# A change to a kernel

A Trainium2 kernel in Tile. Each change is traced through the code before it is run; then its result is given, and at the end why.

## The inputs

From the reference program:

~~~python
D_MODEL = 2048
BATCH = 1
SEQ = 512
DEPTH = 1
N_META = 16
ATTN_WIDTH = D_MODEL // 2
CONV_WIDTH = D_MODEL - ATTN_WIDTH
HEAD_DIM = 128
N_ATTN_HEADS = ATTN_WIDTH // HEAD_DIM
CONV_K = 3
D_FF = -(-(8 * D_MODEL) // (3 * 256)) * 256
Q_BLOCK = 128
IN_COLS = 3 * ATTN_WIDTH + 3 * CONV_WIDTH
EPS = 1e-6
kernel_name = "hymba_stickbreak_shortconv_swiglu"
_drawn_inputs = setup_inputs
def setup_inputs(seed: int = 0) -> dict:
    key = jax.random.key(seed)
    ks = jax.random.split(key, 16)
    f32 = jnp.float32
    def gain(k, shape):
        return 1.0 + 0.02 * jax.random.normal(k, shape, f32)
    return {
        "x": jax.random.normal(ks[0], (BATCH, SEQ, D_MODEL), f32),
        "meta_tokens": jax.random.normal(ks[1], (N_META, D_MODEL), f32),
        "g_mix": gain(ks[2], (DEPTH, D_MODEL)),
        "w_in": jax.random.normal(ks[3], (DEPTH, D_MODEL, IN_COLS), f32) * D_MODEL ** -0.5,
        "g_q": gain(ks[4], (DEPTH, HEAD_DIM)),
        "g_k": gain(ks[5], (DEPTH, HEAD_DIM)),
        "conv_w": jax.random.normal(ks[6], (DEPTH, CONV_K, CONV_WIDTH), f32) * CONV_K ** -0.5,
        "g_attn_out": gain(ks[7], (DEPTH, ATTN_WIDTH)),
        "g_conv_out": gain(ks[8], (DEPTH, CONV_WIDTH)),
        "w_out": jax.random.normal(ks[9], (DEPTH, D_MODEL, D_MODEL), f32) * D_MODEL ** -0.5,
        "g_ffn": gain(ks[10], (DEPTH, D_MODEL)),
        "w_gate": jax.random.normal(ks[11], (DEPTH, D_MODEL, D_FF), f32) * D_MODEL ** -0.5,
        "w_up": jax.random.normal(ks[12], (DEPTH, D_MODEL, D_FF), f32) * D_MODEL ** -0.5,
        "w_down": jax.random.normal(ks[13], (DEPTH, D_FF, D_MODEL), f32) * D_FF ** -0.5,
    }
def setup_inputs(seed=0):
    import zlib
    import numpy as np
    out = dict(_drawn_inputs(seed))
    spreads = {}
    factors = {'g_q': 8.0, 'g_k': 8.0, 'g_attn_out': 5.297, 'g_conv_out': 5.618, 'g_ffn': 5.113}
    for name, (base, spread) in spreads.items():
        noise = np.random.default_rng([zlib.crc32(name.encode()), seed]).standard_normal(out[name].shape)
        drawn = base * np.exp(spread * noise) if base else spread * noise
        out[name] = __import__('jax').numpy.asarray(drawn.astype(out[name].dtype))
    for name, factor in factors.items():
        out[name] = (out[name] * factor).astype(out[name].dtype)
    return out
~~~

## The kernel

This version passes the check below.

~~~python
import math
from contextlib import ExitStack
import concourse.bass as bass
import concourse.tile as tile
from concourse import mybir
from concourse.masks import make_identity
from concourse._compat import with_exitstack
F32 = mybir.dt.float32
F32R = mybir.dt.float32r
AF = mybir.ActivationFunctionType
ALU = mybir.AluOpType
PSUM = bass.MemoryType.PSUM
P = 128
D = 2048
SEQ = 512
META = 16
L = META + SEQ
HEADS = 8
FF = 5632
KT = D // P
FT = FF // P
CHUNKS = (4, 6, 6, 6)
T2 = SEQ // 2
EPS = 1e-6
Q0 = [0, 112, 240, 368, 496]
@with_exitstack
def hybrid_layer(ctx: ExitStack, tc: tile.TileContext, xT, w_in, w_out, w_gu, w_down, vecs, out):
    nc = tc.nc
    ve, sc, gp, pe = nc.vector, nc.scalar, nc.gpsimd, nc.tensor
    def open_pool(name, bufs=1, **kw):
        return tc.alloc_tile_pool(name=name, bufs=bufs, reuse_waits="tile", **kw)
    keep = ctx.enter_context(tc.tile_pool(name="keep", bufs=1))
    npool = open_pool("npool", side="right")
    wpool = open_pool("wpool", side="right")
    const = open_pool("const", side="right")
    tmp = open_pool("tmp", side="right")
    pp = open_pool("pp", 2, space=PSUM)
    sm = open_pool("sm", 4, space=PSUM)
    n_tmp = [0]
    def t512(cols=SEQ, tag="t", bufs=6):
        n_tmp[0] += 1
        return tmp.tile([P, cols], F32, tag=tag, bufs=bufs, name=f"tmp{n_tmp[0]}")
    def small(name):
        return sm.tile([P, 512], F32, tag="sm", name=name)
    vec = keep.tile([P, 75], F32, name="vec")
    gp.dma_start(vec, vecs)
    sc.preload_act_table_set("natural_log_exp_and_others")
    g_mix, g_ffn = vec[:, 0:16], vec[:, 16:32]
    g_att, g_cnv = vec[:, 32:40], vec[:, 40:48]
    g_q, g_k = vec[:, 48:49], vec[:, 49:50]
    cw = vec[:, 50:74]
    ones = const.tile([P, P], F32, name="ones")
    ve.memset(ones, 1.0)
    one = const.tile([P, 1], F32, name="one")
    ve.memset(one, 1.0)
    warm = small("warm")
    for i in range(10):
        pe.matmul(warm[:, :P], ones, ones, start=True, stop=True)
    ident = const.tile([P, P], F32, name="ident")
    make_identity(nc, ident)
    later = const.tile([P, P], F32, name="later")
    gp.affine_select(
        out=later, in_=ones, pattern=[[-1, P]], compare_op=ALU.is_gt, fill=0.0, base=0,
        channel_multiplier=1,
    )
    carry = const.tile([P, P], F32R, name="carry")
    ve.tensor_copy(carry, later)
    ve.tensor_copy(carry[0:1, :], ones[0:1, :])
    ones_r = keep.tile([P, P], F32R, name="ones_r")
    ve.tensor_copy(ones_r, ones)
    later_r = const.tile([P, P], F32R, name="later_r")
    ve.tensor_copy(later_r, later)
    gq_s = const.tile([P, 1], F32, name="gq_s")
    ve.tensor_scalar(gq_s, g_q, 1.0 / math.sqrt(P), None, ALU.mult)
    stream = []
    OUT_TILES = [k + 8 * half for k in range(8) for half in (1, 0)]
    def plan_w(src, n):
        stream.append((src, n))
    FIRST = ((0, 2), (2, 4), (4, 8), (8, 12), (12, 16))
    for a, b in FIRST:
        for c in (8, 0):
            plan_w(w_in[c, a // 8][:, (a % 8) * P : (a % 8 + b - a) * P], b - a)
    for j in range(HEADS):
        for c in (8 + j, j, 16 + j)[0 if j else 2 :]:
            for b in range(2):
                plan_w(w_in[c, b], 8)
    for j in range(HEADS):
        for c in (32 + j, 40 + j, 24 + j):
            for b in range(2):
                plan_w(w_in[c, b], 8)
    for b in range(2):
        plan_w(w_out[OUT_TILES[0], b], 8)
    raws, ready, taken = [], [], [0]
    SUB, AHEAD = 4, 4
    subs = [(i, a, min(a + SUB, n)) for i, (_, n) in enumerate(stream) for a in range(0, n, SUB)]
    def load_raw(pool=wpool, cols=8 * P, **kw):
        i = len(raws)
        src, n = stream[i]
        raws.append(pool.tile([P, cols], F32, name=f"raw{i}", **kw))
        tc.keep_in_program_order(nc.sync.dma_start(raws[i][:, : n * P], src))
    def prepare():
        i, a, b = subs[len(ready)]
        with tc.high_priority():
            if i == len(raws):
                load_raw(tag="raw", bufs=2)
            raw, c = raws[i][:, a * P : b * P], (b - a) * P
            hi = wpool.tile([P, SUB * P], F32R, tag="whi", bufs=AHEAD + 1, name=f"whi{i}_{a}")
            lo = wpool.tile([P, SUB * P], F32R, tag="wlo", bufs=AHEAD + 1, name=f"wlo{i}_{a}")
            sc.copy(hi[:, :c], raw)
            ve.tensor_tensor(lo[:, :c], raw, hi[:, :c].bitcast(F32), ALU.subtract)
        ready.append((hi, lo, b - a))
    def next_w():
        i = taken[0]
        taken[0] += 1
        while len(ready) < min(len(subs), i + 1 + AHEAD):
            prepare()
        hi, lo, n = ready[i]
        return [(hi[:, k * P : (k + 1) * P], lo[:, k * P : (k + 1) * P]) for k in range(n)]
    waiting = []
    def after(k_tiles, work):
        waiting.append([k_tiles, work])
    def tick():
        for w in waiting:
            w[0] -= 1
        while any(w[0] <= 0 for w in waiting):
            w = next(w for w in waiting if w[0] <= 0)
            waiting.remove(w)
            w[1]()
    def product_steps(parts, acts, n):
        k, last = 0, n - 1
        while k <= last:
            for wh, wl in next_w():
                ah, al = acts[k]
                for ps, a, b in parts:
                    pe.matmul(ps, wh, ah[:, a:b], start=k == 0, stop=False)
                for ps, a, b in parts:
                    pe.matmul(ps, wh, al[:, a:b], start=False, stop=False)
                for ps, a, b in parts:
                    pe.matmul(ps, wl, ah[:, a:b], start=False, stop=k == last)
                k += 1
                tick()
            yield
    def product(parts, acts):
        for _ in product_steps(parts, acts, len(acts)):
            pass
    def split(hi, lo, src, eng=ve):
        sc.copy(hi, src)
        eng.tensor_tensor(lo, src, hi.bitcast(F32), ALU.subtract)
    def rsqrt(dst, v, n, y=None, t=None, eng=ve):
        y = t512(n, "r", 3) if y is None else y
        t = t512(n, "r", 3) if t is None else t
        sc.activation(y[:, :n], v, AF.Ln)
        sc.activation(y[:, :n], y[:, :n], AF.Exp, scale=-0.5)
        eng.tensor_tensor(t[:, :n], y[:, :n], y[:, :n], ALU.mult)
        eng.tensor_tensor(t[:, :n], t[:, :n], v, ALU.mult)
        eng.tensor_scalar(t[:, :n], t[:, :n], -0.5, 1.5, ALU.mult, ALU.add)
        eng.tensor_tensor(dst, y[:, :n], t[:, :n], ALU.mult)
    def square_sum(acc, src, first, s=None):
        if first:
            sc.activation(acc, src, AF.Square)
        else:
            s = t512(src.shape[-1], "r", 3)[:, : src.shape[-1]] if s is None else s
            sc.activation(s, src, AF.Square)
            gp.tensor_tensor(acc, acc, s, ALU.add)
    oapool = open_pool("oapool")
    rpool = open_pool("rpool", side="right")
    xpool = open_pool("xpool", KT, side="right")
    raw_first = open_pool("raw_first", side="right")
    H = L // 2
    n_hl = []
    accs = [rpool.tile([P, L], F32, name=f"acc_x{i}") for i in range(2)]
    acc = accs[0]
    ms, r, eps_r2, r2 = accs[1], rpool.tile([P, L], F32, name="r"), accs[1], acc
    def x_scale():
        ve.tensor_tensor(acc, acc, accs[1], ALU.add)
        for a in (0, H):
            ps = small(f"ssx{a}")
            pe.matmul(ps[:, :H], ones, acc[:, a : a + H], start=True, stop=True)
            ve.tensor_scalar(ms[:, a : a + H], ps[:, :H], 1.0 / D, EPS, ALU.mult, ALU.add)
        rsqrt(r, ms, L)
        gp.tensor_scalar(eps_r2, ms, EPS, 0.0, ALU.mult, ALU.add)
        gp.tensor_tensor(r2, r, r, ALU.mult)
    xts = []
    def load_x(k):
        xts.append(xpool.tile([P, L], F32, tag="xt", name=f"xt{k}"))
        nc.sync.dma_start(xts[k], xT[k])
    def split_x(k):
        nh = npool.tile([P, L], F32R, tag=f"nh{k}", name=f"nh{k}")
        nl = npool.tile([P, L], F32R, tag=f"nl{k}", name=f"nl{k}")
        g = g_mix[:, k : k + 1]
        sc.activation(nh, xts[k], AF.Copy, scale=g)
        ve.scalar_tensor_tensor(nl, xts[k], g, nh.bitcast(F32), ALU.mult, ALU.subtract)
        n_hl.append((nh, nl))
    def square_x(k):
        if k < 2:
            sc.activation(accs[k], xts[k], AF.Square)
        else:
            s = t512(L, "r", 3)
            sc.activation(s, xts[k], AF.Square)
            ve.tensor_tensor(accs[k % 2], accs[k % 2], s, ALU.add)
    def halves(ps, n):
        return ps[:, :, :n]
    def two(t):
        return t.rearrange("p (a b) -> p a b", a=2)
    def read_qk(ps, g, cols):
        raw = t512(L, "e", 2)[:, :cols]
        s = t512(L, "e2", 2)[:, :cols]
        raw_v, s_v = (raw, s) if cols == SEQ else (two(raw), two(s))
        sc.activation(s_v, ps, AF.Square)
        sc.activation(raw_v, ps, AF.Copy, scale=g)
        return raw, s, cols
    pk0 = pp.tile([P, 2, 512], F32, tag="pp", name="pk0")
    pq0 = pp.tile([P, 2, 512], F32, tag="pp", name="pq0")
    steps = [
        product_steps([(pk0[:, 0, :H], 0, H), (pk0[:, 1, :H], H, L)], n_hl, KT),
        product_steps([(pq0[:, 0, :], META, L)], n_hl, KT),
    ]
    for a, b in FIRST:
        for i in range(2):
            load_raw(raw_first, (b - a) * P)
            if a == i == 0:
                load_x(0)
        for k in range(max(a, 1), b):
            load_x(k)
    for a, b in FIRST:
        for k in range(a, b):
            split_x(k)
        for step in steps:
            next(step)
    read_k0, read_q0 = read_qk(halves(pk0, H), g_k, L), read_qk(pq0[:, 0, :], gq_s, SEQ)
    for k in range(KT):
        square_x(k)
    after(14, x_scale)
    raw_first.release()
    xpool.release()
    apool = open_pool("apool", side="right")
    kns = [apool.tile([P, 640], F32, name=f"kn{i}") for i in range(1)]
    for t in kns:
        gp.memset(t[:, L:640], 0.0)
    oapool.tile([P, 48], F32, name="pad_oa")
    acc_c = oapool.tile([P, SEQ], F32, name="acc_c")
    acc_a = oapool.tile([P, SEQ], F32, name="acc_a")
    def o_slots(pool, name):
        t = pool.tile([P, 2 * HEADS * SEQ], F32R, name=name)
        return t.rearrange("p (h a t) -> p h a t", h=HEADS, a=2)
    oa_all = o_slots(oapool, "oa")
    oa = []
    def qk_norm(read, dst, parts_of, name):
        raw, s, cols = read
        sh = apool.tile([P, L], F32R, tag="sh", name=f"sh_{name}")[:, :cols]
        sl = apool.tile([P, L], F32R, tag="sl", name=f"sl_{name}")[:, :cols]
        cuts = [(0, cols)] if cols == SEQ else [(0, H), (H, L)]
        split(sh, sl, s)
        def finish():
            v = t512(L, "v", 2)[:, :cols]
            for a, b in cuts:
                q = small(f"ss_{name}{a}")[:, : b - a]
                pe.matmul(q, ones_r, sh[:, a:b], start=True, stop=False)
                pe.matmul(q, ones_r, sl[:, a:b], start=False, stop=True)
                ve.scalar_tensor_tensor(
                    v[:, a:b], q, 1.0 / P, eps_r2[:, L - cols + a : L - cols + b], ALU.mult, ALU.add
                )
            y = t512(L, "e2", 2)[:, :cols]
            rsqrt(y, v, cols)
            ve.tensor_tensor(dst, raw, y, ALU.mult)
            hi, lo, n = parts_of
            split(hi, lo, dst[:, :n])
        return finish
    SEG = [(0, 512), (512, 912), (912, 1344)]
    def head(h):
        if h:
            pk = pp.tile([P, 2, 512], F32, tag="pp", name=f"pk{h}")
            product([(pk[:, 0, :H], 0, H), (pk[:, 1, :H], H, L)], n_hl)
        read = read_qk(halves(pk, H), g_k, L) if h else read_k0
        kn = kns[0]
        kh = apool.tile([P, 384], F32R, tag="kh", name=f"kh{h}")
        kl = apool.tile([P, 384], F32R, tag="kl", name=f"kl{h}")
        after(8 if h else 17, qk_norm(read, kn[:, :L], (kh, kl, 384), f"k{h}"))
        if h:
            pq = pp.tile([P, 2, 512], F32, tag="pp", name=f"pq{h}")
            product([(pq[:, 0, :], META, L)], n_hl)
        read = read_qk(pq[:, 0, :], gq_s, SEQ) if h else read_q0
        qn = apool.tile([P, SEQ], F32, tag="qn", name=f"qn{h}")
        qh = apool.tile([P, SEQ], F32R, tag="qh", name=f"qh{h}")
        ql = apool.tile([P, SEQ], F32R, tag="ql", name=f"ql{h}")
        after(9 if h else 21, qk_norm(read, qn, (qh, ql, SEQ), f"q{h}"))
        pv = pp.tile([P, 2, 512], F32, tag="pp", name=f"pv{h}")
        product([(pv[:, 0, :H], 0, H), (pv[:, 1, :H], H, L)], n_hl)
        vt = t512(L, "e", 2)
        ve.tensor_tensor(two(vt[:, :L]), halves(pv, H), two(r), ALU.mult)
        after(6 if h else 15, lambda: attend(h, kn, kh, kl, qn, qh, ql, vt))
    def attend(h, kn, kh, kl, qn, qh, ql, vt):
        ta, tb = small(f"va{h}"), small(f"vb{h}")
        for b in range(4):
            pe.transpose(ta[:, b * P : (b + 1) * P], vt[:, b * P : (b + 1) * P], ident)
        pe.transpose(tb[:16, :P], vt[:, 512:L], ident)
        vh = apool.tile([P, 384], F32R, tag="vh", name=f"vh{h}")
        vl = apool.tile([P, 384], F32R, tag="vl", name=f"vl{h}")
        v32 = apool.tile([P, 256], F32, tag="v32", name=f"v32{h}")
        split(vh, vl, ta[:, :384])
        ve.tensor_copy(v32[:, :P], ta[:, 384:512])
        ve.tensor_copy(v32[:16, P:], tb[:16, :P])
        zs = []
        for b in range(3):
            z = small(f"z{h}_{b}")
            kk, q0 = slice(b * P, (b + 1) * P), Q0[b]
            n = SEQ - q0
            pe.matmul(z[:, :n], kh[:, kk], qh[:, q0:], start=True, stop=False)
            pe.matmul(z[:, :n], kh[:, kk], ql[:, q0:], start=False, stop=False)
            pe.matmul(z[:, :n], kl[:, kk], qh[:, q0:], start=False, stop=True)
            zs.append(z)
        z = zs[2]
        pe.matmul(z[:, 272:416], kn[:, 384:512], qn[:, 368:], start=True, stop=True)
        pe.matmul(z[:, 416:432], kn[:, 512:640], qn[:, 496:], start=True, stop=True)
        lw = apool.tile([P, 1344], F32, tag="lw", name=f"lw{h}")
        sp = apool.tile([P, 1344], F32, tag="sp", name=f"sp{h}")
        lb = apool.tile([P, 1344], F32, tag="lb", name=f"lb{h}")
        def causal(t, s):
            regions = {0: [(0, 112, 16)], 1: [(0, P, 0)], 2: [(0, P, 0), (272, 400, 0), (416, 432, 0)]}
            for a, b, base in regions[s]:
                v = t[:, SEG[s][0] + a : SEG[s][0] + b]
                gp.affine_select(
                    out=v, in_=v, pattern=[[1, b - a]], compare_op=ALU.is_gt, fill=0.0,
                    base=base, channel_multiplier=-1,
                )
        hl, ws = [None] * 3, [None] * 3
        for s in (2, 1, 0):
            a, b = SEG[s]
            z = zs[s][:, : b - a]
            sc.activation(lw[:, a:b], z, AF.Abs)
            sc.activation(lw[:, a:b], lw[:, a:b], AF.Exp, scale=-1.0)
            sc.activation(lw[:, a:b], lw[:, a:b], AF.Ln, bias=one[:, 0:1])
            ve.scalar_tensor_tensor(sp[:, a:b], z, 0.0, lw[:, a:b], ALU.max, ALU.add)
            ve.scalar_tensor_tensor(lb[:, a:b], z, 0.0, lw[:, a:b], ALU.min, ALU.subtract)
            causal(sp, s)
            th = apool.tile([P, b - a], F32R, tag=f"th{s}", name=f"sph{h}_{s}")
            tl = apool.tile([P, b - a], F32R, tag=f"tl{s}", name=f"spl{h}_{s}")
            split(th, tl, sp[:, a:b])
            hl[s] = (th, tl)
            if s == 2:
                late = lw[:, a : a + 288]
                ve.tensor_copy(late[:, :P], sp[:, 1184:1312])
                ve.tensor_tensor(late[:, P:144], sp[:, 1312:1328], sp[:, 1328:1344], ALU.add)
                gp.memset(late[:, 144:272], 0.0)
                ve.tensor_copy(late[:, 272:], sp[:, 1328:1344])
                bh = apool.tile([P, 288], F32R, tag="bh", name=f"bh{h}")
                bl = apool.tile([P, 288], F32R, tag="bl", name=f"bl{h}")
                split(bh, bl, late)
            else:
                gp.memset(lw[0:1, a : a + Q0[s + 1] - Q0[s]], 0.0)
        def sums(s):
            a, b = SEG[s]
            th, tl = hl[s]
            c = small(f"c{h}_{s}")
            if s == 2:
                pe.matmul(c[:, :432], later_r, th, start=True, stop=False)
                pe.matmul(c[:, :432], later_r, tl, start=False, stop=False)
                pe.matmul(c[:, P:416], ones_r, bh, start=False, stop=False)
                pe.matmul(c[:, P:416], ones_r, bl, start=False, stop=True)
            else:
                pe.matmul(c[:, : b - a], carry, th, start=True, stop=False)
                pe.matmul(c[:, : b - a], carry, tl, start=False, stop=True)
            if s:
                n, (a0, b0) = SEQ - Q0[s], SEG[s - 1]
                th, tl = hl[s - 1]
                ve.tensor_tensor(lw[0:1, b0 - n : b0], c[0:1, :n], sp[0:1, a : a + n], ALU.add)
                split(th[0:1, :], tl[0:1, :], lw[0:1, a0:b0])
                after(6, lambda: sums(s - 1))
            ve.tensor_tensor(lb[:, a:b], lb[:, a:b], c[:, : b - a], ALU.subtract)
            sc.activation(lw[:, a:b], lb[:, a:b], AF.Exp)
            causal(lw, s)
            n = (512, 400, 272)[s]
            th = apool.tile([P, b - a], F32R, tag=f"th{s}", name=f"wh{h}_{s}")
            tl = apool.tile([P, b - a], F32R, tag=f"tl{s}", name=f"wl{h}_{s}")
            split(th[:, :n], tl[:, :n], lw[:, a : a + n])
            ws[s] = (th[:, :n], tl[:, :n])
            if s == 0:
                after(11, lambda: mix(ws))
        def mix(ws):
            o = small(f"o{h}")
            for b in range(3):
                kk, q0 = slice(b * P, (b + 1) * P), Q0[b]
                th, tl = ws[b]
                pe.matmul(o[:, q0:], vh[:, kk], th, start=b == 0, stop=False)
                pe.matmul(o[:, q0:], vh[:, kk], tl, start=False, stop=False)
                pe.matmul(o[:, q0:], vl[:, kk], th, start=False, stop=False)
            pe.matmul(o[:, Q0[3] :], v32[:, :P], lw[:, 1184:1328], start=False, stop=False)
            pe.matmul(o[:, Q0[4] :], v32[:16, P:], lw[:16, 1328:1344], start=False, stop=True)
            g = g_att[:, h : h + 1]
            oh, ol = oa_all[:, h, 0], oa_all[:, h, 1]
            sc.activation(oh, o, AF.Copy, scale=g)
            ve.scalar_tensor_tensor(ol, o, g, oh.bitcast(F32), ALU.mult, ALU.subtract)
            square_sum(acc_a, o, h == 0)
            oa.append((oh, ol))
        after(14, lambda: sums(2))
    for h in range(HEADS):
        head(h)
    def token_scale(acc, dst, count, name, work, eng=ve):
        sh, sl, v, y, t = work
        split(sh, sl, acc, eng)
        ps = small(f"ss_{name}")
        pe.matmul(ps, ones_r, sh, start=True, stop=False)
        pe.matmul(ps, ones_r, sl, start=False, stop=True)
        ve.tensor_scalar(v, ps, 1.0 / count, EPS, ALU.mult, ALU.add)
        rsqrt(dst, v, SEQ, y, t, eng)
    def scale_a():
        sh, sl = (tmp.tile([P, SEQ], F32R, tag=t, bufs=2, name=f"{t}_a") for t in ("e", "e2"))
        token_scale(acc_a, acc_a, 1024, "a", (sh, sl, t512(SEQ, "v", 2)[:, :SEQ], None, None))
    C0, CH = 12, (L - 12) // 2
    oc = []
    for j in range(HEADS):
        pc = pp.tile([P, 2, 512], F32, tag="pp", name=f"pc{j}")
        product([(pc[:, 0, :CH], C0, C0 + CH), (pc[:, 1, :CH], C0 + CH, L)], n_hl)
        cu = t512(2 * CH, "e", 2)[:, : 2 * CH]
        ve.tensor_tensor(two(cu), halves(pc, CH), two(r2[:, C0:]), ALU.mult)
        pu = pp.tile([P, 2, 512], F32, tag="pp", name=f"pu{j}")
        product([(pu[:, 0, :CH], C0, C0 + CH), (pu[:, 1, :CH], C0 + CH, L)], n_hl)
        ve.tensor_tensor(two(cu), halves(pu, CH), two(cu), ALU.mult)
        y = t512(SEQ, "e2", 2)[:, :SEQ]
        sc.activation(y, cu[:, 2 : 2 + SEQ], AF.Copy, scale=cw[:, 3 * j : 3 * j + 1])
        for t in (1, 2):
            ve.scalar_tensor_tensor(
                y, cu[:, 2 + t : 2 + t + SEQ], cw[:, 3 * j + t : 3 * j + t + 1], y, ALU.mult, ALU.add
            )
        pb = pp.tile([P, 2, 512], F32, tag="pp", name=f"pb{j}")
        product([(pb[:, 0, :], META, L)], n_hl)
        gb = t512(SEQ, "v", 2)[:, :SEQ]
        ve.tensor_tensor(gb, pb[:, 0, :], r[:, META:], ALU.mult)
        gp.tensor_tensor(y, y, gb, ALU.mult)
        g = g_cnv[:, j : j + 1]
        if j == 0:
            assert not waiting
            after(10, scale_a)
            apool.release()
            ocpool = open_pool("ocpool")
            oc_all = o_slots(ocpool, "oc")
        oh, ol = oc_all[:, j, 0], oc_all[:, j, 1]
        sc.activation(oh, y, AF.Copy, scale=g)
        ve.scalar_tensor_tensor(ol, y, g, oh.bitcast(F32), ALU.mult, ALU.subtract)
        square_sum(acc_c, y, j == 0)
        oc.append((oh, ol))
    ps_out = [pp.tile([P, 2, 512], F32, tag="pp", name="po0")]
    product([(ps_out[0][:, 0, :], 0, SEQ)], oa)
    product([(ps_out[0][:, 1, :], 0, SEQ)], oc)
    assert not waiting and len(ready) == taken[0] == len(subs)
    rpool.release()
    tmp.release()
    const.release()
    wpool.release()
    npool.release()
    hpool = open_pool("hpool", side="right")
    sw = open_pool("sw", side="right")
    acc_h = hpool.tile([P, SEQ], F32, name="acc_h")
    hpool.tile([P, 24], F32, name="pad_h")
    pairs = []
    def gate_up(f):
        return 8, [w_gu[n, f, k] for k in range(2) for n in range(2)]
    def two_down(j, n):
        return 2 * n, [
            w_down[4 * j + m : 4 * j + m + 3 : 2, k, :, : n * P].rearrange("t p c -> p t c") for k in range(2) for m in range(2)
        ]
    for f in range(FT):
        pairs.append(gate_up(f))
    k0 = CHUNKS[0]
    for j in range(KT // 4):
        pairs.append(two_down(j, k0))
    for n in CHUNKS[1:]:
        for j in range(KT // 2):
            pairs.append((n, [w_down[2 * j + m, k][:, k0 * P : (k0 + n) * P] for k in range(2) for m in range(2)]))
        k0 += n
    quads, sums, split_w, used = {}, {}, [], [0]
    S_AHEAD = 2
    ORDER = ("21", "11", "12", "22")
    WIDE = 2 * KT - 2
    def load_quad(i, q):
        if i < len(pairs):
            n, srcs = pairs[i]
            quads[i, q] = sw.tile([P, 8 * P], F32, tag=f"b{q}", name=f"b{q}_{i}")[:, : n * P]
            src, dst = srcs[("11", "12", "21", "22").index(q)], quads[i, q]
            if len(src.shape) == 3:
                dst = dst.rearrange("p (t c) -> p t c", t=2)
            nc.sync.dma_start(dst, src)
    wide = []
    def load_wide():
        i = len(wide)
        q = ORDER[(i + 2) % 4]
        if i < WIDE:
            wide.append(sw.tile([P, 8 * P], F32, tag=f"b{q}", name=f"wide{i}"))
            nc.sync.dma_start(wide[i], w_out[OUT_TILES[1 + i // 2], i % 2])
        else:
            wide.append(None)
            load_quad(0, q)
    def split_quad(src, n):
        t = sw.tile([P, 2, 8 * P], F32R, tag="s", bufs=S_AHEAD + 1, name=f"s{len(split_w)}")
        hi, lo = (t[:, i, : n * P] for i in range(2))
        sc.copy(hi, src)
        ve.tensor_tensor(lo, src, hi.bitcast(F32), ALU.subtract)
        split_w.append((hi, lo))
    def add_quads(i, name, a, b):
        n = pairs[i][0]
        sums[name] = sw.tile([P, 8 * P], F32, tag="sum", bufs=2, name=f"{name}_{i}")[:, : n * P]
        ve.tensor_tensor(sums[name], a, b, ALU.add)
    def add_t3(i, b):
        add_quads(i, "t3", b["12"], b["22"])
        load_quad(i + 1, "12")
    def add_last(i, b):
        ve.tensor_tensor(sums["t2"], sums["t2"], b["21"], ALU.add)
        load_quad(i + 1, "21")
    FIRST_ORDER = (5, 0, 1, 2, 3, 4, 6)
    def prepare_pair():
        if len(split_w) < WIDE:
            with tc.high_priority():
                split_quad(wide[len(split_w)], 8)
                load_wide()
            return
        i, s = divmod(len(split_w) - WIDE, 7)
        if i == len(pairs):
            return
        n = pairs[i][0]
        if i == 0:
            s = FIRST_ORDER[s]
        with tc.high_priority():
            b = {q: quads[i, q] for q in ("11", "12", "21", "22") if (i, q) in quads}
            if s == 0:
                split_quad(b["11"], n)
                add_quads(i, "t1", b["11"], b["12"])
                load_quad(i + 1, "11")
            elif s == 1:
                split_quad(sums["t1"], n)
                sums["t2"] = sums["t1"]
                ve.tensor_tensor(sums["t2"], sums["t2"], b["22"], ALU.add)
                if i:
                    add_t3(i, b)
            elif s == 2:
                split_quad(sums["t2"], n)
                if not i:
                    add_t3(i, b)
            elif s == 3:
                split_quad(b["22"], n)
                load_quad(i + 1, "22")
            elif s == 4:
                split_quad(sums["t3"], n)
            elif s == 5:
                split_quad(b["21"], n)
                if i:
                    add_last(i, b)
            else:
                if not i:
                    add_last(i, b)
                split_quad(sums["t2"], n)
    def prepare_ahead(n):
        while len(split_w) < min(WIDE + 7 * len(pairs), used[0] + n):
            prepare_pair()
    def wide_product(ps, acts):
        prepare_ahead(1 + S_AHEAD)
        hi, lo = split_w[used[0]]
        used[0] += 1
        for k, (ah, al) in enumerate(acts):
            kk = slice(k * P, (k + 1) * P)
            pe.matmul(ps, hi[:, kk], ah, start=k == 0, stop=False)
            pe.matmul(ps, hi[:, kk], al, start=False, stop=False)
            pe.matmul(ps, lo[:, kk], ah, start=False, stop=k == 7)
            tick()
    def block_product(ps, act, start):
        prepare_ahead(1 + S_AHEAD)
        i = (used[0] - WIDE) // 7
        hi, lo = split_w[used[0]]
        used[0] += 1
        m = ps.shape[-1] // T2
        n = pairs[i][0] // m
        for j in range(m):
            p, skip = ps[:, j * T2 : (j + 1) * T2], m > 1 or not start
            for k in range(n):
                kk = slice((j * n + k) * P, (j * n + k + 1) * P)
                pe.matmul(p, hi[:, kk], act[:, 0, k], start=start and j == k == 0, stop=False, skip_group_check=skip)
                pe.matmul(p, hi[:, kk], act[:, 1, k], start=False, stop=False, skip_group_check=skip)
                pe.matmul(p, lo[:, kk], act[:, 0, k], start=False, stop=k == n - 1, skip_group_check=skip)
    def pair_product(acts, c1, c2, fourth=None):
        i, cols = (used[0] - WIDE) // 7, c1.shape[-1]
        def bank(name):
            return xyz.tile([P, 512], F32, tag=name, name=f"{name}{i}")[:, :cols]
        def side(name):
            n = {"p1": 0, "p5": 1, "u2": 2}[name]
            if cols == T2 or not n:
                return sides[:, n * T2 : n * T2 + cols]
            return c2[:, 2 - n]
        y, z, x = bank("y"), bank("z"), bank("x")
        p1, p5, u2 = side("p1"), side("p5"), side("u2")
        if not i:
            block_product(y, acts[5], True)
        block_product(x, acts[0], True)
        sc.copy(p1, x)
        block_product(z, acts[1], True)
        sc.copy(p5, z)
        block_product(x, acts[2], False)
        sc.copy(u2, x)
        block_product(z, acts[3], False)
        ve.scalar_tensor_tensor(c2[:, 0], z, -1.0, u2, ALU.mult, ALU.subtract)
        if fourth:
            fourth()
        block_product(x, acts[4], False)
        ve.scalar_tensor_tensor(c2[:, 1], x, -1.0, p5, ALU.mult, ALU.subtract)
        if i:
            block_product(y, acts[5], True)
        ve.tensor_tensor(c1[:, 0], y, p1, ALU.add)
        block_product(x, acts[6], False)
        return x
    dram = ctx.enter_context(tc.tile_pool(name="dram", bufs=1, space=bass.MemoryType.DRAM))
    fpool = open_pool("fpool", side="right")
    hbuf = open_pool("hbuf", side="right")
    def slots(pool, dt, m, n, name, **kw):
        c = 2 * m * n * T2
        t = pool.tile([P, c + 64], dt, name=name, **kw)
        t = t[:, 4 : 4 + c].rearrange("p (s a k t) -> p s a k t", s=m, a=2, k=n)
        return [t[:, s] for s in range(m)]
    def slot(pool, dt, n, tag, name):
        return slots(pool, dt, 1, n, name, tag=tag)[0]
    def pad(pool, n):
        pool.tile([P, n // 4], F32, name=f"pad_{pool.name}")
    acts = {}
    for i in (0, 1, 2, 5):
        acts[i] = slot(fpool, F32R, 8, f"f{i}", f"f{i}")
    pad(fpool, 160)
    fx = {i: dram.tile([P, 2, 8, T2], F32R, name=f"fx{i}") for i in (3, 4, 6)}
    for _ in range(4):
        load_wide()
    def wide_tmp(tag, dt=F32, bufs=1):
        n_tmp[0] += 1
        return hbuf.tile([P, SEQ], dt, tag=tag, bufs=bufs, name=f"w{n_tmp[0]}")
    def scale_c():
        v = hbuf.tile([P, 2 * SEQ], F32, tag="st", name="scale_v")
        w = (wide_tmp("t1", F32R), wide_tmp("t2", F32R), wide_tmp("h", bufs=2), v[:, :SEQ], wide_tmp("s"))
        token_scale(acc_c, acc_c, 1024, "c", w)
    after(3, scale_c)
    for i, j in enumerate(OUT_TILES):
        hj = wide_tmp("h", bufs=2)
        gp.dma_start(hj, xT[j][:, META:])
        if i + 1 < KT:
            ps_out.append(pp.tile([P, 2, 512], F32, tag="pp", name=f"po{i + 1}"))
            wide_product(ps_out[i + 1][:, 0, :], oa)
            wide_product(ps_out[i + 1][:, 1, :], oc)
        ps = ps_out[i]
        t1, t2 = wide_tmp("t1"), wide_tmp("t2")
        half, k = divmod(j, 8)
        if half == 1:
            src = hbuf.tile([P, 8, T2], F32, tag="src", name=f"src{k}")
        def residual(eng):
            ve.tensor_tensor(t1, ps[:, 0, :], acc_a, ALU.mult)
            eng.tensor_tensor(hj, hj, t1, ALU.add)
            ve.tensor_tensor(t2, ps[:, 1, :], acc_c, ALU.mult)
            eng.tensor_tensor(hj, hj, t2, ALU.add)
            sc.activation(src[:, 2 * half : 2 * half + 2], two(hj), AF.Copy, scale=g_ffn[:, j : j + 1])
        def split_f(s, i):
            split(acts[s][:, 0, k], acts[s][:, 1, k], src[:, i])
        def mixed_blocks():
            split_f(0, 0)
            ve.tensor_tensor(src[:, 4], src[:, 3], src[:, 1], ALU.subtract)
            split_f(1, 4)
            ve.scalar_tensor_tensor(src[:, 5], src[:, 4], -1.0, src[:, 0], ALU.mult, ALU.subtract)
            split_f(2, 5)
            ve.scalar_tensor_tensor(src[:, 6], src[:, 5], -1.0, src[:, 2], ALU.mult, ALU.subtract)
            ve.tensor_tensor(src[:, 7], src[:, 0], src[:, 1], ALU.subtract)
        if i == KT - 1:
            with tc.high_priority(1 << 20):
                residual(ve)
                square_sum(acc_h, hj, False, wide_tmp("s"))
                mixed_blocks()
            ocpool.release()
            oapool.release()
            fp = open_pool("fp")
            sides = fp.tile([P, 3 * T2], F32, name="sides")
            rings_p = {0: open_pool("ring_0")}
            pad(rings_p[0], 32)
            rings, n_ring, ring = {}, [6], {}
            groups = {0: (0, 1), 1: (1, 2), 3: (1, 1), 4: (1, 1), 5: (1, 1), 6: (2, 1), 7: (2, 5)}
            def new_places(i):
                p, m = groups[i]
                for n, t in enumerate(slots(rings_p[p], F32R, m, 6, f"ring{i}", tag=f"ring{i}")):
                    ring[i + n] = t
            def ring_place():
                n_ring[0] += 1
                return ring[(n_ring[0] - 1) % 12]
            new_places(0)
            fpool_last = open_pool("fpool_last")
            acts[3], acts[4] = slots(fpool_last, F32R, 2, 8, "f34")
            acts[6] = slot(fpool_last, F32R, 8, "f6", "f6")
            for s, n in ((3, 7), (4, 7), (6, 8)):
                for part in range(2):
                    gp.dma_start(acts[s][:, part, :n], fx[s][:, part, :n], max_dma_last_dim=4096)
            split_f(3, 6)
            split_f(4, 7)
        else:
            residual(gp if half else ve)
            if half:
                split_f(5, 2)
                st = hbuf.tile([P, 2, 2, T2], F32R, tag="st", name=f"st{j}")[:, :, 0]
                split(st[:, 0], st[:, 1], src[:, 3])
                gp.dma_start(fx[6][:, :, k], st)
            else:
                mixed_blocks()
                st = hbuf.tile([P, 2, 2, T2], F32R, tag="st", name=f"st{j}")
                split(st[:, 0], st[:, 1], src[:, 6:8])
                for n, s in enumerate((3, 4)):
                    gp.dma_start(fx[s][:, :, k], st[:, :, n])
        if i < KT - 1:
            square_sum(acc_h, hj, i == 0, wide_tmp("s"))
        (gp if i < KT - 1 else nc.sync).dma_start(out[j], hj)
    assert not waiting
    acts = [acts[s] for s in range(7)]
    hbuf.release()
    sm.release()
    pp.release()
    xyz = open_pool("xyz", 2, space=PSUM)
    sm = open_pool("sm2", 1, space=PSUM)
    apool = open_pool("apool")
    def h_scale():
        w = apool.tile([P, 5, SEQ], F32R, tag="s5", name="work_r")
        a, b = apool.tile([P, 2, SEQ], F32, tag="odd", name="work_a"), apool.tile([P, SEQ], F32, tag="even", name="work_b")
        with tc.high_priority(1 << 20):
            token_scale(acc_h, acc_h, D, "h", (w[:, 0], w[:, 1], a[:, 0], a[:, 1], b), gp)
    r_h = two(acc_h)
    fd = [[dram.tile([P, 2, n, T2], F32R, name=f"fd{c}_{s}") for s in range(7)] for c, n in enumerate(CHUNKS)]
    at = [(c, k) for c, n in enumerate(CHUNKS) for k in range(n)]
    def store_acts(blks, n, slots, kp):
        t = apool.tile([P, 2, n, T2], F32R, tag=f"s{n}", name=f"s{kp}_{n}")
        split(t[:, 0], t[:, 1], blks)
        c, k = at[kp]
        for i, s in enumerate(slots):
            if kp < FT // 2 - 1:
                gp.dma_start(fd[c][s][:, :, k], t[:, :, i])
            else:
                nc.sync.dma_start(fd[c][s][:, :, k].bitcast(F32), t[:, :, i].bitcast(F32))
    even = [None]
    def gate(f, g1, u1, x):
        if f < 2 * CHUNKS[0]:
            ve.tensor_tensor(u1, u1, r_h, ALU.mult)
        sc.copy(g1[:, 1], x)
        ve.tensor_tensor(g1, g1, r_h, ALU.mult)
        sc.activation(g1, g1, AF.Silu)
        if f % 2 == 0:
            even[0] = even_f = apool.tile([P, 3, T2], F32, tag="even", name=f"even{f}")
            ve.tensor_tensor(even_f[:, 0:3:2], g1, u1, ALU.mult)
            ve.tensor_tensor(even_f[:, 1], even_f[:, 0], even_f[:, 2], ALU.subtract)
            store_acts(even_f[:, 0:2], 2, (0, 4), f // 2)
        else:
            even_f = even[0]
            odd = apool.tile([P, 5, T2], F32, tag="odd", name=f"odd{f}")
            ve.tensor_tensor(odd[:, 0:2], g1, u1, ALU.mult)
            ve.tensor_tensor(odd[:, 2], odd[:, 1], even_f[:, 2], ALU.subtract)
            ve.scalar_tensor_tensor(odd[:, 3], odd[:, 2], -1.0, even_f[:, 0], ALU.mult, ALU.subtract)
            ve.scalar_tensor_tensor(odd[:, 4], odd[:, 3], -1.0, odd[:, 0], ALU.mult, ALU.subtract)
            store_acts(odd, 5, (5, 6, 1, 2, 3), f // 2)
    def load_acts(c, s):
        if c < len(CHUNKS):
            n = CHUNKS[c]
            if c:
                rings[c, s] = ring_place()[:, :, :n]
            elif s:
                rings[c, s] = slot(first, F32R, n, f"first{s}", f"first{s}")
            else:
                rings[c, s] = ring[0][:, :, :n]
            for part in range(2):
                gp.dma_start(rings[c, s][:, part], fd[c][s][:, part], max_dma_last_dim=3072)
    for f in range(FT):
        g1 = apool.tile([P, 2, T2], F32, tag="c1", name=f"g{f}")
        u1 = apool.tile([P, 2, T2], F32, tag="c2", name=f"u{f}")
        x = pair_product(acts, g1, u1, None if f else h_scale)
        if f < FT - 1:
            gate(f, g1, u1, x)
        if f == 2 * CHUNKS[0] + 1:
            load_acts(0, 0)
    fpool.release()
    first = open_pool("ring_first", side="right")
    with tc.high_priority(1 << 20):
        for s in range(1, 7):
            load_acts(0, s)
    d_first = first.tile([P, 4, SEQ], F32, name="d_first")
    pad(first, 11936 - 8192)
    gate(FT - 1, g1, u1, x)
    apool.release()
    fpool_last.release()
    cpool = open_pool("cpool")
    d = cpool.tile([P, 4, SEQ], F32, name="d")
    rings_p[2] = open_pool("ring_b")
    new_places(6)
    new_places(7)
    def add_down(j, c):
        gp.dma_start(two(out[j]), c, accum_op=ALU.add)
    def part(c, n):
        return c[:, :, n * T2 : (n + 1) * T2]
    def down(c1, c2, acts, j, so_far):
        x = pair_product(acts, c1, c2)
        ve.tensor_tensor(c2, c2, r_h, ALU.mult)
        if so_far:
            ve.tensor_tensor(c2, c2, so_far[1], ALU.add)
            nc.sync.dma_start(two(out[2 * j + 1]), c2)
        else:
            add_down(2 * j + 1, c2)
        for k, src in enumerate((c1[:, 0], x)):
            ve.tensor_tensor(c1[:, k], src, r_h[:, k], ALU.mult)
            if so_far:
                ve.tensor_tensor(c1[:, k], c1[:, k], so_far[0][:, k], ALU.add)
        if so_far:
            nc.sync.dma_start(two(out[2 * j]), c1)
        else:
            add_down(2 * j, c1)
    for j in range(KT // 4):
        for s in range(2 * j - 2, 2 * j) if j else ():
            load_acts(1, s)
        c1, c2 = ((d, d_first)[j % 2][:, m : m + 2] for m in (0, 2))
        x = pair_product([rings[0, s] for s in range(7)], c1, c2)
        if j == KT // 4 - 1:
            first.release()
            rings_p[1] = open_pool("ring_a", side="right")
            for i in (1, 3, 4, 5):
                new_places(i)
            pad(rings_p[1], 160)
            load_acts(1, 6)
        sc.copy(c1[:, 1], x)
        for m, c in ((1, c2), (0, c1)):
            for n in range(2):
                add_down(4 * j + 2 * n + m, part(c, n))
    for c in range(1, len(CHUNKS)):
        for j in range(KT // 2):
            if 1 <= j <= 5:
                load_acts(c + 1, j - 1)
            c1, c2 = (two(d[:, j % 2 * 2 + m]) for m in range(2))
            so_far = None
            if c == len(CHUNKS) - 1 and j == KT // 2 - 1:
                hh = slots(rings_p[1], F32, 1, 6, "hh", tag="ring4")[0]
                so_far = [hh[:, :, n] for n in range(2)]
                for n in range(2):
                    gp.dma_start(so_far[n], two(out[2 * j + n]))
            down(c1, c2, [rings[c, s] for s in range(7)], j, so_far)
            if j == KT // 2 - 1:
                for s in (5, 6):
                    load_acts(c + 1, s)
    rings_p[2].release()
    cpool.release()
    rings_p[1].release()
    rings_p[0].release()
    fp.release()
    sm.release()
    xyz.release()
    sw.release()
    hpool.release()
def kernel(**inputs):
    import numpy as np
    import concourse.bacc as bacc
    from concourse.bass_utils import run_bass_kernel_spmd
    def a(name):
        return np.asarray(inputs[name])
    def tiles(w, rows):
        k, n = w.shape
        t = w.reshape(k // rows, rows // P, P, n // P, P).transpose(3, 0, 2, 1, 4)
        return np.ascontiguousarray(t).reshape(n // P, k // rows, P, rows)
    def cols(v):
        return v.reshape(-1, P).T
    xT = np.concatenate([a("meta_tokens"), a("x")[0]], axis=0).T
    down = a("w_down")[0].reshape(FT // 2, 2, P, KT, P).transpose(3, 1, 2, 0, 4)
    arrays = {
        "xT": np.ascontiguousarray(xT).reshape(KT, P, L),
        "w_in": tiles(a("w_in")[0], 1024),
        "w_out": tiles(a("w_out")[0], 1024),
        "w_gu": np.stack([tiles(a("w_gate")[0], 1024), tiles(a("w_up")[0], 1024)]),
        "w_down": np.ascontiguousarray(down).reshape(KT, 2, P, FT // 2 * P),
        "vecs": np.ascontiguousarray(
            np.concatenate(
                [
                    cols(a("g_mix")[0]),
                    cols(a("g_ffn")[0]),
                    cols(a("g_attn_out")[0]),
                    cols(a("g_conv_out")[0]),
                    cols(a("g_q")[0]),
                    cols(a("g_k")[0]),
                    a("conv_w")[0].reshape(3, HEADS, P).transpose(2, 1, 0).reshape(P, 3 * HEADS),
                    np.zeros((P, 1), np.float32),
                ],
                axis=1,
            )
        ),
    }
    nc = bacc.Bacc("TRN2", target_bir_lowering=False, num_devices=1)
    args = [nc.dram_tensor(n, v.shape, mybir.dt.from_np(v.dtype), kind="ExternalInput").ap() for n, v in arrays.items()]
    out = nc.dram_tensor("out_T", (KT, P, SEQ), F32, kind="ExternalOutput").ap()
    with tile.TileContext(nc) as tc:
        hybrid_layer(tc, *args, out)
    r = run_bass_kernel_spmd(nc, [arrays], core_ids=[0])
    got = r.results[0]["out_T"]
    return np.ascontiguousarray(got.reshape(D, SEQ).T).reshape(1, SEQ, D)
~~~

## The check

Each version is built for the chip and then run in the instruction-level simulator with its race detector on. The run must end, and the outputs must be finite and agree with the reference within bounds. A version can fail by a data race, a semaphore race, a deadlock, NaN or inf, wrong values, a read of memory that it has not written, or a refusal by the build. The simulator fills memory that was never written with NaN and refuses most reads of bytes that still belong to an earlier tile. Tile gives a tile its slot at its first write; tiles of one tag take their slots in the order in which the code first writes them, while other ready work may be reordered; a deadlock over slots is found when the kernel is built. The race detector takes semaphore waits and drains, with what follows from them, as order. Queue order serves between TensorE's matmuls and transposes, except in the row-tile case below; on another engine it does not order a compute instruction's write after an earlier compute instruction's read, whatever the distance. It also counts as data races, when nothing orders them, two engines on one PSUM bank and 32-partition quadrant, reads included; two matmuls from different row tiles of one tiling mode into one bank and quadrant; and two Pool instructions in which different Q7 cores both read or both write the same 16 partitions, the cores being counted from each operand's start partition. A wait on an engine's compute instruction covers its earlier compute instructions. Most reads of SBUF or PSUM bytes last written under another tensor's name are refused, padding included.

## Change 1, to the kernel above

~~~diff
--- before.py
+++ after.py
@@ -207,8 +207,8 @@
         s = t512(L, "e2", 2)[:, :cols]
         raw_v, s_v = (raw, s) if cols == SEQ else (two(raw), two(s))
         sc.activation(s_v, ps, AF.Square)
-        sc.activation(raw_v, ps, AF.Copy, scale=g)
-        return raw, s, cols
+        last = sc.activation(raw_v, ps, AF.Copy, scale=g)
+        return raw, s, cols, last
     pk0 = pp.tile([P, 2, 512], F32, tag="pp", name="pk0")
     pq0 = pp.tile([P, 2, 512], F32, tag="pp", name="pq0")
     steps = [
@@ -228,9 +228,12 @@
         for step in steps:
             next(step)
     read_k0, read_q0 = read_qk(halves(pk0, H), g_k, L), read_qk(pq0[:, 0, :], gq_s, SEQ)
-    for k in range(KT):
+    for k in range(6):
         square_x(k)
-    after(14, x_scale)
+    with tc.issue_after(read_k0[3].ins):
+        for k in range(6, KT):
+            square_x(k)
+    after(17, x_scale)
     raw_first.release()
     xpool.release()
     apool = open_pool("apool", side="right")
@@ -246,7 +249,7 @@
     oa_all = o_slots(oapool, "oa")
     oa = []
     def qk_norm(read, dst, parts_of, name):
-        raw, s, cols = read
+        raw, s, cols = read[:3]
         sh = apool.tile([P, L], F32R, tag="sh", name=f"sh_{name}")[:, :cols]
         sl = apool.tile([P, L], F32R, tag="sl", name=f"sl_{name}")[:, :cols]
         cuts = [(0, cols)] if cols == SEQ else [(0, H), (H, L)]
@@ -275,7 +278,7 @@
         kn = kns[0]
         kh = apool.tile([P, 384], F32R, tag="kh", name=f"kh{h}")
         kl = apool.tile([P, 384], F32R, tag="kl", name=f"kl{h}")
-        after(8 if h else 17, qk_norm(read, kn[:, :L], (kh, kl, 384), f"k{h}"))
+        after(8 if h else 20, qk_norm(read, kn[:, :L], (kh, kl, 384), f"k{h}"))
         if h:
             pq = pp.tile([P, 2, 512], F32, tag="pp", name=f"pq{h}")
             product([(pq[:, 0, :], META, L)], n_hl)
@@ -283,7 +286,7 @@
         qn = apool.tile([P, SEQ], F32, tag="qn", name=f"qn{h}")
         qh = apool.tile([P, SEQ], F32R, tag="qh", name=f"qh{h}")
         ql = apool.tile([P, SEQ], F32R, tag="ql", name=f"ql{h}")
-        after(9 if h else 21, qk_norm(read, qn, (qh, ql, SEQ), f"q{h}"))
+        after(9 if h else 23, qk_norm(read, qn, (qh, ql, SEQ), f"q{h}"))
         pv = pp.tile([P, 2, 512], F32, tag="pp", name=f"pv{h}")
         product([(pv[:, 0, :H], 0, H), (pv[:, 1, :H], H, L)], n_hl)
         vt = t512(L, "e", 2)
~~~

### Trace

1. The diff, hunk by hunk.
   - `read_qk` keeps the handle of its last ScalarE instruction and returns a fourth element. No buffer changes.
   - The first-layer squares are cut into k = 0..5 and k = 6..15. The second part is traced under `tc.issue_after(read_k0[3].ins)`. Buffers touched: `accs[0]`, `accs[1]`, `xt` tiles, tag "r" (3 slots).
   - `after(14, x_scale)` becomes `after(17, x_scale)`. `x_scale` writes `acc`, `ms`, `r`, `eps_r2`, `r2`, and uses two "sm" PSUM tiles and two "r" tiles.
   - `qk_norm` unpacks `read[:3]`.
   - The head 0 key finish moves from 17 to 20 ticks.
   - The head 0 query finish moves from 21 to 23 ticks.

2. Unpacking. `read_qk` now returns `raw, s, cols, last`. Its callers are the line building `read_k0, read_q0` and the two `read = ... if h else ...` lines in `head`. All of these go into `qk_norm`, which takes `read[:3]`. No other line unpacks the result, so the arity is consistent. `read_k0[3]` is the handle of `sc.activation(raw_v, ps, AF.Copy, scale=g)`, which runs on ScalarE.

3. Could the new edge close a cycle? The edge goes from the key copy to the ScalarE squares of k = 6..15. The key copy needs `pk0`, hence all 16 `split_x` results and the raw weights of `raw_first`. `split_x(k)` reads `xts[k]` and writes `nh`, `nl`; none of these wait for a square. `xpool` has KT = 16 buffers of tag "xt", so no x tile waits for another's release. The "r" tag has 3 slots: k = 2, 3, 4 take them, k = 5 waits for the VectorE add of k = 2, and so on. Those adds depend only on squares and on `accs`. `read_qk` uses tags "e" and "e2", not "r". The copy therefore never waits for a square, and the edge closes no cycle.

4. The squares as arithmetic. k = 0 and 1 write `accs[0]` and `accs[1]`; k = 2..15 add into `accs[k % 2]`. Both loops together still cover 0..15 in order, so the sums are unchanged. `raw_first.release()` and `xpool.release()` still follow the last square in the code.

5. The tick counts. `after(k_tiles, work)` puts a counter in `waiting`. `tick()` first does `w[0] -= 1` for each entry, then runs entries with `w[0] <= 0`. A tick happens once per k tile inside `product_steps`, and in `wide_product` much later. Which ticks fall between the registration of `x_scale` and its first consumer?
   - The 16 k tiles of `pk0` and `pq0` are consumed by `next(step)` in the loop over `FIRST`, before the registration. Those ticks do not count.
   - `head(0)` skips both `if h:` products.
   - The only product of `head(0)` is `product([(pv[:, 0, :H], 0, H), (pv[:, 1, :H], H, L)], n_hl)`. `len(n_hl)` is 16, so k runs 0..15 and `tick()` is called 16 times. The stream agrees: for j = 0 the slice `[0 if j else 2 :]` leaves only `16 + j`, two blocks of 8, cut into four subs of 4.

6. Running the counters by hand for `head(0)`.
   - Before the product: x_scale 17, key finish 20, query finish 23.
   - After tick 1: 16, 19, 22.
   - After tick 14: 3, 6, 9. In the earlier version `x_scale` stood at 0 here and was called.
   - After tick 16: 1, 4, 7. Nothing has run.
   - The product ends, and the next traced line is `ve.tensor_tensor(two(vt[:, :L]), halves(pv, H), two(r), ALU.mult)`.

7. Does anything write `r` before that read? `r` is created as `rpool.tile([P, L], F32, name="r")`, with no write at creation. Its only writer is `rsqrt(r, ms, L)` inside `x_scale`, by `eng.tensor_tensor(dst, y[:, :n], t[:, :n], ALU.mult)`. `x_scale` is called at tick 17, which is the first k tile of head 1's `pk` product. That is traced after `vt` of head 0. The read therefore precedes the only write in program order.

8. Could the scheduler still put the write first? Dependencies are formed from the tile's access history in traced order. Here the read comes first, so the later write of `r` is a write after a read and must wait for the `vt` instruction. Reordering of ready work cannot reverse that pair. The `vt` multiply thus reads `r` with no written contents. `r` also gets its slot only at its first write, so this read falls even before the tile owns its bytes. Under either view it is a read of memory never written under that name.

9. The remaining consumers, briefly. At tick 17 `x_scale` runs, at tick 20 the key finish reads `eps_r2`, at 23 the query finish reads it. `eps_r2` is written in `x_scale`, so these are in order. `attend` for head 0 is registered with 15 after tick 16 and comes at tick 31, after both finishes. Head 1 registers its key finish with 8 after its own `pk` product, at tick 32, so it comes at 40, after `attend` of head 0 at 31; the single `kn` buffer keeps its order. `r2` and the later uses of `r` in heads 1..7 and the convolution come after tick 17. Only head 0's `vt` is misplaced.

10. PSUM within the moved work: `x_scale` takes two "sm" tiles at tick 17, the finishes take theirs at 20 and 23, and each is read by a VectorE instruction soon after its matmul. The tag has 4 slots and the code order is the allocation order, so no new wait arises that an unfinished later tile would hold.

11. Weighing. The new ordering edge and the split loop close cleanly. The delay of 17 exceeds the 16 ticks of head 0's only product, so `r` is read before its only write, on every schedule. The forecast is a read of unwritten memory. The alternative ways it could show are a refusal or slot deadlock at the build because `r` has no slot yet, or NaN in `vt`; the refused read is the most direct.

Verdict before the run: it reads memory that it has not written, or goes out of bounds (chance of passing: 3 in 100).

### Result

The version deadlocked.

~~~text
DeadlockException: Deadlock detected!
Tile tmp19_640 (needed by I-641, InstTensorTensor from kernel.py::293) is waiting for a slot of tag 'e' of pool 'tmp' (bufs=2); all of that tag's slots are held by tmp1_447, tmp3_451.
Tile tmp25_701 (needed by I-704, InstTensorTensor from kernel.py::154) is waiting for a slot of tag 'r' of pool 'tmp' (bufs=3); all of that tag's slots are held by tmp20_662, tmp21_663, tmp24_700.
Tile raw18_1016 (needed by I-1017, InstDMACopy from kernel.py::100) is waiting for a slot of tag 'raw' of pool 'wpool' (bufs=2); all of that tag's slots are held by raw16_898, raw17_953.
Tile pq1_897 (needed by I-904, InstMatmult from kernel.py::135) is waiting for a slot of tag 'pp' of pool 'pp' (bufs=2); all of that tag's slots are held by pk1_642, pv0_523.
Tile whi16_4_916 (needed by I-918, InstTensorCopy from kernel.py::109) is waiting for a slot of tag 'whi' of pool 'wpool' (bufs=5); all of that tag's slots are held by whi14_0_645, whi14_4_711, whi15_0_758, whi15_4_786, whi16_0_900.
If the tiles on a line above must be live at the same time, raise bufs= for their tag or give some of them another tag.
  line 889, in kernel: with tile.TileContext(nc) as tc:
~~~

## Trying a fix

Step 7 found the fault: `x_scale` is traced after `vt`. `tmp19_640` is `vt` (I-641); its 'e' slots await head 0's finishes. The key finish awaits `tmp25_701`, while `tmp20_662` and `tmp21_663` await the `r` write, held behind `vt`. `x_scale` must run by tick 16.

~~~diff
--- before.py
+++ after.py
@@ -234,5 +234,5 @@
         for k in range(6, KT):
             square_x(k)
-    after(17, x_scale)
+    after(16, x_scale)
     raw_first.release()
     xpool.release()
~~~

The sixteenth tick calls `x_scale` inside head 0's value product, so `r` is written before `vt` is traced. Its "r" tiles then free without `vt`, the key finish at 20 gets both of its own, and `vt` gets an "e" slot. The finishes still precede `attend` at 31. The main risk is an edge or slot wait that the first cycle hid, from the delayed squares or the finishes at 20 and 23; the slot order per tag is otherwise the passing one. Chance of passing: 89 in 100.

The patched version passed the check.

The run confirms that one tick less removes the reported cycle and that no second fault lay behind it; the patched version was not run on a chip. The patch cures the fault and adds no order beyond what `vt` needs. It gives up one of the three ticks by which `x_scale` was delayed. A direct call of `x_scale` before the `vt` line is another place to mend. The split squares and the counts 20 and 23 passed together.

## Why change 1 failed

The rule comes from the code and the message together: traced order decides which of a read and a write of `r` waits, and a slot stays held until the last reader of its tile has run. A deferred writer must therefore be called before the first traced read. In the first kernel the count 14 lay within the product's 16 ticks, so `vt` could wait for its "e" slot without holding up the finish that frees it.

On a chip. The build stops while the instructions are being ordered, so no program exists and nothing reaches a chip.

The trace in hindsight. Steps 5 to 7 found the misplaced read. Step 8 rightly said that the write of `r` "must wait for the `vt` instruction", but assumed that `vt` itself could run. It never asked for the slot of `vt = t512(L, "e", 2)`, although both "e" slots hold the raw tiles of `read_k0` and `read_q0` until the finishes.

Step 9 cleared the finishes through `eps_r2` alone. `rsqrt(y, v, cols)` needs two of three "r" slots while the `x_scale` pair still holds two: 2 + 2 exceeds 3. Step 3 had looked at tag "r" only for the squares.

Step 11 named a slot deadlock, but for `r` lacking its own slot, which is not the mechanism. Slot deadlocks are found when the kernel is built, so this one came before any simulated read.

To carry over. When a deferred write is moved past a read of its tile, follow the resulting write-after-read wait through the slots that both sides hold or need before forecasting an unwritten read; a slot cycle stops the build first.
